# A change to a kernel

A Trainium2 kernel in Tile. Each change is traced through the code before it is run; then its result is given, and at the end why.

## The inputs

From the reference program:

~~~python
D_MODEL = 1024
BATCH = 1
SEQ = 512
DEPTH = 2
GRID_W = 64
CTX_LEN = 256
N_MIXERS = 4
HEAD_DIM = 64
ROPE_BASE = 10000.0
RMS_EPS = 1e-6
D_FF = ((8 * D_MODEL // 3 + 255) // 256) * 256
N_MOD = 6
DA_HEADS = D_MODEL // (2 * HEAD_DIM)
DA_VDIM = 2 * HEAD_DIM
Q_BLOCK = 128
SC_WIDTH = 3
WA_HEADS = D_MODEL // HEAD_DIM
WA_KV_HEADS = 4
WINDOW = 128
W_BLOCK = WINDOW
HG_EXPAND = 128
HG_HEADS = D_MODEL // HG_EXPAND
HG_DK = HG_EXPAND
HG_DV = D_MODEL // HG_HEADS
HG_FDIM = HG_HEADS * HG_DK
CHUNK = 64
kernel_name = 'hybrid_interleaved_diffusion_block'
_drawn_inputs = setup_inputs
def setup_inputs(seed: int = 0) -> dict:
    key = jax.random.key(seed)
    keys = jax.random.split(key, 32)
    counter = [0]
    def nrm(shape, scale):
        k = keys[counter[0]]
        counter[0] += 1
        return jax.random.normal(k, shape, jnp.float32) * scale
    D, F = D_MODEL, D_FF
    nA, nB, nC, nD = n_layers_of(0), n_layers_of(1), n_layers_of(2), n_layers_of(3)
    wa_cols = (WA_HEADS + 2 * WA_KV_HEADS) * HEAD_DIM
    return {
        'x': nrm((BATCH, SEQ, D), 1.0),
        'c': nrm((BATCH, D), 1.0),
        'ctx': nrm((BATCH, CTX_LEN, D), 1.0),
        'c_ctx': nrm((D,), 1.0),
        'ada_w': nrm((DEPTH, D, N_MOD * D), 0.5 * D ** -0.5),
        'ada_b': nrm((DEPTH, N_MOD * D), 0.02),
        'norm1_g': 1.0 + nrm((DEPTH, D), 0.02),
        'norm2_g': 1.0 + nrm((DEPTH, D), 0.02),
        'ffn_w_in': nrm((DEPTH, D, 2 * F), D ** -0.5),
        'ffn_w_out': nrm((DEPTH, F, D), F ** -0.5),
        'final_g': 1.0 + nrm((D,), 0.02),
        'da_wqkv': nrm((nA, D, 3 * D), D ** -0.5),
        'da_lambda': nrm((nA, 4, HEAD_DIM), 0.1),
        'da_subln_g': 1.0 + nrm((nA, DA_VDIM), 0.02),
        'da_wo': nrm((nA, D, D), D ** -0.5),
        'sc_w_in': nrm((nB, D, 3 * D), D ** -0.5),
        'sc_conv_w': nrm((nB, SC_WIDTH, D), SC_WIDTH ** -0.5),
        'sc_w_out': nrm((nB, D, D), D ** -0.5),
        'wa_wqkv': nrm((nC, D, wa_cols), D ** -0.5),
        'wa_sinks': nrm((nC, WA_HEADS), 0.5),
        'wa_wo': nrm((nC, WA_HEADS * HEAD_DIM, D), D ** -0.5),
        'hg_w_in': nrm((nD, D, 5 * D), D ** -0.5),
        'hg_lb': nrm((2, DEPTH, HG_FDIM), 0.1),
        'hg_gnorm_g': 1.0 + nrm((nD, HG_DV), 0.02),
        'hg_wo': nrm((nD, D, D), D ** -0.5),
    }
def setup_inputs(seed=0):
    import zlib
    import numpy as np
    out = dict(_drawn_inputs(seed))
    spreads = {}
    factors = {'norm1_g': 4.739,
     'norm2_g': 6.482,
     'final_g': 2.941,
     'da_lambda': 4.038,
     'da_subln_g': 8.0}
    for name, (base, spread) in spreads.items():
        noise = np.random.default_rng([zlib.crc32(name.encode()), seed]).standard_normal(out[name].shape)
        drawn = base * np.exp(spread * noise) if base else spread * noise
        out[name] = jnp.asarray(drawn.astype(out[name].dtype))
    for name, factor in factors.items():
        out[name] = (out[name] * factor).astype(out[name].dtype)
    return out
~~~

## The kernel

This version passes the check below. Parts that the changes do not touch are left out, as marked.

~~~python
import math
from contextlib import ExitStack
import numpy as np
import concourse.bass as bass
import concourse.tile as tile
from concourse import mybir
from concourse.masks import make_identity
from concourse._compat import with_exitstack
F32 = mybir.dt.float32
F32R = mybir.dt.float32r
AF = mybir.ActivationFunctionType
ALU = mybir.AluOpType
AX = mybir.AxisListType
PSUM = bass.MemoryType.PSUM
P = 128
EPS = 1e-6
SWAP = [i ^ 16 for i in range(32)]
LAM_INIT = 0.8 - 0.6 * math.exp(-0.3 * 0)
@with_exitstack
def block_kernel(
    es: ExitStack,
    tc: tile.TileContext,
# ... lines 23 to 25 left out
):
    nc = tc.nc
    T = x.shape[1]
    C = ctx.shape[1]
    D = x.shape[2]
    F = ffn_w_out.shape[1]
    DB, FB, TB, CB = D // P, F // P, T // P, C // P
    KV = T + C
    KB = KV // P
    NH = D // P
    HD = 64
    H2 = T // 2
    halves = ((0, H2), (H2, T))
    const = es.enter_context(tc.tile_pool(name="const", bufs=1))
    wp, nw = tc.alloc_tile_pool(name="wp", bufs=3), 3
    def split(hi, lo, src):
        nc.scalar.copy(hi, src)
        nc.vector.tensor_tensor(lo, src, hi.bitcast(F32), op=ALU.subtract)
    def split_w(raw, w, name, dst=None):
        hi, lo = dst or (
            wp.tile([P, 1024], F32R, tag=f"w{n}", bufs=nw, name=f"w{n}_{name}") for n in ("hi", "lo")
        )
        split(hi[:, :w], lo[:, :w], raw[:, :w])
        return hi, lo
    def load_w(src, name, dst=None):
        n, ncol = src.shape[0] // P, src.shape[1]
        w = n * ncol
        raw = wp.tile([P, 1024], F32, tag="raw", name=f"raw_{name}")
        nc.sync.dma_start(
            raw[:, :w].rearrange("p (k c) -> p k c", c=ncol),
            src.rearrange("(k p) c -> p k c", p=P),
        )
        return tuple(
            t[:, :w].rearrange("p (k c) -> p k c", c=ncol) for t in split_w(raw, w, name, dst)
        )
    def mm3(ps, sh, sl, mh, ml, start, stop):
        nc.tensor.matmul(ps, sh, mh, start=start, stop=False)
        nc.tensor.matmul(ps, sh, ml, start=False, stop=False)
        nc.tensor.matmul(ps, sl, mh, start=False, stop=stop)
    def gemm_block(ps, ws, mov):
        n, k = len(mov), 0
        for wh, wl in ws:
            for i in range(wh.shape[1]):
                mm3(ps, wh[:, i, :], wl[:, i, :], mov[k][0], mov[k][1], k == 0, k == n - 1)
                k += 1
    def cut(mov, a, b):
        return [(h[:, a:b], l[:, a:b]) for h, l in mov]
    ident = const.tile([P, P], F32, name="ident")
    make_identity(nc, ident)
    ones_f = const.tile([P, P], F32, name="ones_f")
    nc.vector.memset(ones_f, 1.0)
    ones_r = const.tile([P, P], F32R, name="ones_r")
    nc.vector.tensor_copy(ones_r, ones_f)
    const.tile([P, 128], F32, name="pad")
    mhalf = const.tile([P, 8], F32, name="mhalf")
    nc.vector.memset(mhalf, -0.5)
    edge = tc.alloc_tile_pool(name="edge", bufs=1, side="right")
    edge.tile([P, 248], F32, name="edge")
    h_pool = tc.alloc_tile_pool(name="hp", bufs=1, side="right")
    ap1 = tc.alloc_tile_pool(name="ap", bufs=2)
    ap2 = tc.alloc_tile_pool(name="ap2", bufs=2)
    psB = tc.alloc_tile_pool(name="psB", bufs=2, space=PSUM)
    early = ("ada", "araw", "qt", "kt", "rcos", "rsin", "sw", "rt")
    class ap:
        @staticmethod
        def tile(shape, dtype, tag, **kw):
            return (ap2 if tag in early else ap1).tile(shape, dtype, tag=tag, **kw)
    for tag, n, bufs in (
        [(f"Or{h}", 512, 1) for h in range(NH)] + [("qs0", 1024, 2), ("qs1", 1024, 2)]
        + [("e", 768, 3), ("pth", 768, 3), ("ptl", 768, 3), ("ks0", 768, 2), ("ks1", 768, 2)]
        + [(f"v{p}{t}", 256, 2) for t in range(KB) for p in "hl"]
        + [("sq", 512, 1), ("dg1", 512, 1)]
        + [(t, 4, 2) for t in ("sv", "sr", "rh", "rl")] + [(t, 4, 3) for t in ("rr", "mx")] + [("ss", 8, 2), ("den", 8, 2)]
# ... lines 99 to 101 left out
    ):
        ap.tile([P, n], F32, tag=tag, bufs=bufs, name=f"place_{tag}")
    hx = [(h_pool.tile([P, T], F32R, name=f"hh{k}"), h_pool.tile([P, T], F32R, name=f"hl{k}"))
          for k in range(DB)]
    hc = [(h_pool.tile([P, C], F32R, name=f"ch{k}"), h_pool.tile([P, C], F32R, name=f"cl{k}"))
          for k in range(DB)]
    xt_dram = nc.dram_tensor("xt_spill", [DB, P, T], F32, kind="Internal").ap()
    rows = lambda v: v.rearrange("(j p) -> j p", p=P)
    st1, st2 = (ap.tile([P, P], F32, tag=t, name=n) for t, n in (("ks1", "st1"), ("ks1", "st2")))
# ... lines 111 to 114 left out
    nc.sync.dma_start(st1[16:64, :], rows(ada_b[0]))
    nc.sync.dma_start(st1[64:72, :], rows(norm1_g[0]))
    def load_ada0(k, hf):
        raw = wp.tile([P, 1024], F32, tag="raw", name=f"raw_a{k}_{hf}")
        rv = raw.rearrange("p (k s c) -> p k s c", s=2, c=P)
        for s in range(2):
            nc.sync.dma_start(
                rv[:, :, s, :],
                ada_w[0, hf * 512:(hf + 1) * 512, s * D + k * P:s * D + (k + 1) * P]
                .rearrange("(k p) c -> p k c", p=P),
            )
        return raw
    def nat(src, t, tag, bufs, name):
        n = ap.tile([P, D], F32, tag=tag, bufs=bufs, name=name)
        nc.sync.dma_start(n, src[0, t * P:(t + 1) * P, :])
        return n
    raws0 = [load_ada0(0, 0)]
    xn = [nat(x, t, tag, bufs, f"xn{t}")
          for t, (tag, bufs) in enumerate((("ada", 1), ("qt", 1), ("qs0", 2), ("qs0", 2)))]
    raws0.append(load_ada0(0, 1))
    cn = [nat(ctx, t, "qs1", 2, f"cn{t}") for t in range(CB)]
    def to_columns(st, name):
        v = const.tile([P, P], F32, name=name)
        pv = psB.tile([P, 512], F32, tag="pt", name=f"ps_{name}")[:, :P]
        nc.tensor.transpose(pv, st, ident)
        nc.vector.tensor_copy(v, pv)
        return v
    V1 = to_columns(st1, "V1")
    sil = const.tile([P, 2, DB], F32, name="sil")
    nc.scalar.activation(sil.rearrange("p a b -> p (a b)"), V1[:, 0:16], AF.Silu)
    cst = const.tile([P, DB, 32], F32, name="cst")
    nc.vector.memset(cst, 0.0)
    nc.vector.tensor_copy(cst[:, :, 0:2], sil.rearrange("p a b -> p b a"))
    pick = const.tile([P, 2], F32, name="pick")
# ... lines 149 to 151 left out
    mod = [const.tile([P, 48], F32, name=f"mod{l}") for l in range(2)]
    def spread(r, n, tag, name):
        ps = psB.tile([P, 512], F32, tag=tag, name=f"spr{name}")[:, :n * P]
        for t in range(n):
            nc.tensor.transpose(ps[:, t * P:(t + 1) * P], r[:, t:t + 1].to_broadcast([P, P]), ident)
        return ps
    def nat_rstd(src, tag, name):
        nb = len(src)
        ss = ap.tile([P, 8], F32, tag="ss", name=f"ss{name}")
        for t in range(nb):
            for f in range(2):
                junk = ap.tile([P, 512], F32, tag="sq", bufs=1, name=f"junk{name}")
                nc.scalar.activation(
                    junk, src[t][:, f * 512:(f + 1) * 512], AF.Square,
                    accum_out=ss[:, t + 4 * f:t + 4 * f + 1],
                )
        v = ap.tile([P, 4], F32, tag="sv", name=f"sv{name}")[:, :nb]
        nc.vector.tensor_tensor(v, ss[:, :nb], ss[:, 4:4 + nb], op=ALU.add)
        nc.vector.tensor_scalar(v, v, 1.0 / D, EPS, op0=ALU.mult, op1=ALU.add)
        r = ap.tile([P, 4], F32, tag="sr", name=f"sr{name}")[:, :nb]
        nc.gpsimd.tensor_tensor(r, v, mhalf[:, :nb], op=ALU.pow)
        ps = spread(r, nb, "pt", name)
        o = ap.tile([P, 512], F32, tag=tag, bufs=2 if tag == "ks0" else 1, name=f"rs{name}")[:, :nb * P]
        nc.vector.tensor_copy(o, ps)
        return o
    def norm_apply(pool, tag, dst, src, rstd, a, b, n):
        t = pool.tile([P, 512], F32, tag=tag, name="na")[:, :n]
        nc.vector.scalar_tensor_tensor(t, src, a, rstd, op0=ALU.mult, op1=ALU.mult)
        nc.scalar.activation(dst[0], t, AF.Identity, bias=b)
        return nc.vector.scalar_tensor_tensor(
            dst[1], t, b, dst[0].bitcast(F32), op0=ALU.add, op1=ALU.subtract
        )
    m0 = const.tile([P, DB, 2, 2], F32, name="m0")
    A0 = const.tile([P, DB, 2], F32, name="A0")
    bias0 = V1[:, 16:32].rearrange("p (s k) -> p k s", s=2)
    def ada0(k, raws):
        pm = psB.tile([P, 512], F32, tag="pt", name=f"pm{k}")[:, 0:256]
        for hf in range(2):
            for i in range(4):
                nc.tensor.matmul(
                    pm[32 * i:32 * i + 32, :], cst[:, 4 * hf + i, :], raws[hf][:, i * 256:(i + 1) * 256],
                    start=(hf == 0), stop=(hf == 1),
                )
        mr = ap.tile([P, 256], F32, tag="dg1", bufs=1, name=f"mr{k}")
        nc.scalar.copy(mr, pm)
        pt = psB.tile([P, 512], F32, tag="pt", name=f"pmt{k}")[:, :4].rearrange("p (s m) -> p s m", s=2)
        for s in range(2):
            nc.tensor.matmul(pt[:, s, :], mr[:, s * P:(s + 1) * P], pick, start=True, stop=True)
        nc.vector.tensor_tensor(
            m0[:, k], pt, bias0[:, k, :, None].to_broadcast([P, 2, 2]), op=ALU.add
        )
        nc.vector.tensor_scalar(
            A0[:, k], m0[:, k, 1], 1.0, V1[:, 64 + k:65 + k], op0=ALU.add, op1=ALU.mult
        )
    XT0 = [ap.tile([P, T], F32, tag=f"Or{k}", bufs=1, name=f"XT{k}") for k in range(DB)]
    rx = nat_rstd(xn, "sw", "x")
    for k in range(0, DB, 2):
        pt = psB.tile([P, 2, T], F32, tag="S", name=f"ptx{k}")
        for a in range(2):
            for t in range(TB):
                nc.tensor.transpose(pt[:, a, t * P:(t + 1) * P], xn[t][:, (k + a) * P:(k + a + 1) * P], ident)
            nc.vector.tensor_copy(XT0[k + a], pt[:, a, :])
        if k == 0:
            ada0(0, raws0)
    rc = nat_rstd(cn, "ks0", "c")
    ctt = [ap.tile([P, 4, C], F32, tag="araw", name=f"ct{i}") for i in range(2)]
    CT = [ctt[k // 4][:, k % 4, :] for k in range(DB)]
    for i in range(2):
        pt = psB.tile([P, 4, C], F32, tag="S", name=f"ptc{i}")
        for a in range(4):
            k = 4 * i + a
            for t in range(CB):
                nc.tensor.transpose(pt[:, a, t * P:(t + 1) * P], cn[t][:, k * P:(k + 1) * P], ident)
        for a in (0, 2):
            nc.scalar.copy(ctt[i][:, a:a + 2, :], pt[:, a:a + 2, :])
    vps = [psB.tile([P, 1024], F32, tag="S", name=f"vps{i}") for i in range(2)]
    qps = psB.tile([P, 512], F32, tag="acc", name="qps")
    kps = psB.tile([P, 512], F32, tag="acc", name="kps")
    kcps = vps[1][:, 512:768]
    for k in range(DB):
        raws = raws0 if k == 0 else [load_ada0(k, hf) for hf in range(2)]
        raw = ap.tile([P, 512], F32, tag="e", bufs=3, name=f"raw_w0_{k}")
        qkv = da_wqkv[0, k * P:(k + 1) * P, :].rearrange("p (s c) -> p s c", s=3)
        nc.sync.dma_start(raw[:, 0:256].rearrange("p (s c) -> p s c", s=2), qkv[:, 0:2, 0:P])
        last_w = nc.sync.dma_start(raw[:, 256:512], qkv[:, 2, 0:256])
        if k:
            ada0(k, raws)
        norm_apply(ap, "rt", hx[k], XT0[k], rx, A0[:, k, 0:1], m0[:, k, 0, 0:1], T)
        wh = ap.tile([P, 512], F32R, tag="pth", bufs=3, name=f"w0h_{k}")
        wl = ap.tile([P, 512], F32R, tag="ptl", bufs=3, name=f"w0l_{k}")
        nc.scalar.copy(wh, raw)
        nc.vector.tensor_tensor(wl, raw, wh.bitcast(F32), op=ALU.subtract)
        for t in range(TB):
            mm3(
                vps[0][:, t * 256:(t + 1) * 256],
                hx[k][0][:, t * P:(t + 1) * P], hx[k][1][:, t * P:(t + 1) * P],
                wh[:, 256:512], wl[:, 256:512], k == 0 and t % 2 == 0, k == DB - 1 and t % 2 == 1,
            )
        for o, ps in ((0, qps), (P, kps)):
            mm3(ps, wh[:, o:o + P], wl[:, o:o + P], hx[k][0], hx[k][1], k == 0, k == DB - 1)
        norm_apply(ap, "rt", hc[k], CT[k], rc, A0[:, k, 1:2], m0[:, k, 0, 1:2], C)
        for t in range(CB):
            mm3(
                vps[1][:, t * 256:(t + 1) * 256],
                hc[k][0][:, t * P:(t + 1) * P], hc[k][1][:, t * P:(t + 1) * P],
                wh[:, 256:512], wl[:, 256:512], k == 0 and t % 2 == 0, k == DB - 1 and t % 2 == 1,
            )
        mm3(kcps, wh[:, P:2 * P], wl[:, P:2 * P], hc[k][0], hc[k][1], k == 0, k == DB - 1)
    rcos = ap.tile([P, T], F32, tag="rcos", name="rcos", bufs=1)
    rsin = ap.tile([P, T], F32, tag="rsin", name="rsin", bufs=1)
    nc.sync.dma_start(rcos, rope_cos)
    rsw = ap.tile([P, T], F32, tag="sw", name="rsw", bufs=1)
    nc.sync.dma_start(rsw, rope_sin)
    nc.vector.stream_shuffle(rsin, rsw, SWAP)
    lamr = ap.tile([P, 4, HD], F32, tag="sq", name="lamr", bufs=1)
    nc.sync.dma_start(
        lamr.rearrange("p a b -> p (a b)"),
        da_lambda.rearrange("o a b -> o (a b)").to_broadcast([P, 4 * HD]),
    )
    with tc.issue_after(last_w.ins):
        for k in range(DB):
            nc.sync.dma_start(xt_dram[k], XT0[k])
    nc.sync.dma_start(st2[0:48, :], rows(ada_b[1]))
    nc.sync.dma_start(st2[48:56, :], rows(norm1_g[1]))
    for l in range(2):
        nc.sync.dma_start(st2[56 + 8 * l:64 + 8 * l, :], rows(norm2_g[l]))
    for j in range(3):
        nc.sync.dma_start(st2[72 + 8 * j:80 + 8 * j, :], rows(sc_conv_w[0, j]))
    nc.sync.dma_start(st2[96:97, :], da_subln_g)
# ... lines 281 to 285 left out
    gsub = const.tile([P, 1], F32, name="gsub")
    nc.vector.tensor_scalar(gsub, V2[:, 96:97], (1.0 - LAM_INIT) * math.sqrt(P), None, op0=ALU.mult)
    nlam = const.tile([P, 1], F32, name="nlam")
    ld = ap.tile([P, 2], F32, tag="ld", name="ld", bufs=1)
# ... lines 290 to 295 left out
    def ada_steps(l, j, pool, ps_pool, spread_sum):
        acc = pool.tile([P, D], F32, tag="ada", bufs=1, name=f"ada{l}_{j}")
        for k in range(DB):
            raw = pool.tile([P, D], F32, tag="araw", name=f"araw{l}_{j}_{k}")
            nc.sync.dma_start(raw, ada_w[l, k * P:(k + 1) * P, j * D:(j + 1) * D])
            s = sil[:, 0, k:k + 1]
            if k == 0:
                nc.vector.tensor_scalar(acc, raw, s, None, op0=ALU.mult)
            else:
                nc.vector.scalar_tensor_tensor(acc, raw, s, acc, op0=ALU.mult, op1=ALU.add)
            if k < DB - 1:
                yield
        m = mod[l][:, 8 * j:8 * j + 8]
        if not spread_sum:
            ps = ps_pool.tile([P, 512], F32, tag="acc", name=f"pada{l}_{j}")[:, :DB]
            for k in range(DB):
                nc.tensor.matmul(
                    ps[:, k:k + 1], acc[:, k * P:(k + 1) * P], ones_f[:, 0:1], start=True, stop=True
                )
            nc.vector.tensor_tensor(m, ps, adab[l][:, 8 * j:8 * j + 8], op=ALU.add)
            yield
            return
        hi, lo = (pool.tile([P, D], F32R, tag="araw", name=f"ada{n}{l}_{j}") for n in "hl")
        split(hi, lo, acc)
        yield
        for hf in range(2):
            ps = ps_pool.tile([P, 512], F32, tag="pada", bufs=1, name=f"pada{l}_{j}_{hf}")
            for i, w in enumerate((hi, lo)):
                nc.tensor.matmul(ps, ones_r, w[:, hf * 512:(hf + 1) * 512], start=(i == 0), stop=(i == 1))
            d = acc[:, hf * 512:(hf + 1) * 512].rearrange("p (a b) -> p a b", b=P)
            nc.vector.tensor_tensor(
                d, ps.rearrange("p (a b) -> p a b", b=P), ident[:, None, :].to_broadcast([P, 4, P]),
                op=ALU.mult,
            )
            yield
        nc.vector.reduce_sum(out=m, in_=acc.rearrange("p (a b) -> p a b", b=P), axis=AX.X)
        nc.vector.tensor_tensor(m, m, adab[l][:, 8 * j:8 * j + 8], op=ALU.add)
        yield
    def steps(*gens):
        for g in gens:
            yield from g
    On = [None] * NH
    later = []
    def rope(ps, tmp, name):
        r = ap.tile([P, T], F32, tag="rt", name=f"rt{name}")
        b = ap.tile([P, T], F32, tag="sw", bufs=1, name=f"sw{name}")
        nc.vector.tensor_tensor(b, ps, rsin, op=ALU.mult)
        nc.vector.tensor_tensor(r, ps, rcos, op=ALU.mult)
        nc.vector.stream_shuffle(tmp, b, SWAP)
        nc.vector.tensor_tensor(r, r, tmp, op=ALU.add)
        return r
    def halves_to(dst, src, both):
        for m in range(2):
            s = src[64 * m:64 * m + 64]
            for d in range(2):
                o = dst[m][64 * d:64 * d + 64]
                nc.sync.dma_start(o.bitcast(F32), s if both else s[:, d, :])
    def finish_q(h, ps):
        qt = ap.tile([P, 2, T], F32, tag="qt", bufs=1, name=f"qt{h}")
        r = rope(ps, qt[:, 1, :], f"q{h}")
        nc.scalar.activation(qt[:, 0, :].bitcast(F32R), r, AF.Copy, scale=HD ** -0.5)
        nc.vector.scalar_tensor_tensor(
            qt[:, 1, :].bitcast(F32R), r, HD ** -0.5, qt[:, 0, :], op0=ALU.mult, op1=ALU.subtract
        )
        q = [ap.tile([P, 2, T], F32R, tag=f"qs{m}", name=f"qs{h}_{m}") for m in range(2)]
        halves_to(q, qt, True)
        return q
    def finish_k(h, ps, psc):
        kt = ap.tile([P, 2, KV], F32, tag="kt", bufs=1, name=f"kt{h}")
        r = rope(ps, kt[:, 1, :T], f"k{h}")
        split(kt[:, 0, T:].bitcast(F32R), kt[:, 1, T:].bitcast(F32R), psc)
        split(kt[:, 0, :T].bitcast(F32R), kt[:, 1, :T].bitcast(F32R), r)
        ks = [ap.tile([P, KV], F32R, tag=f"ks{m}", name=f"ks{h}_{m}") for m in range(2)]
        halves_to(ks, kt, False)
        return ks
    def finish_v(g, t, ps):
        v = ap.tile([P, 256], F32, tag=f"vh{t}", name=f"v{g}_{t}")
        nc.scalar.copy(v, ps)
        return v
    def v_load(g):
        cols = slice(2 * D + 256 * g, 2 * D + 256 * (g + 1))
        return [load_w(da_wqkv[0, a * 512:(a + 1) * 512, cols], f"wv{g}_{a}") for a in range(2)]
    def v_tile(g, t, ws):
        src, o = (hx, t * P) if t < TB else (hc, (t - TB) * P)
        ps = psB.tile([P, 512], F32, tag="acc", name=f"psv{g}_{t}")[:, :256]
        for k in range(DB):
            wh, wl = ws[k // 4]
            mm3(
                ps, src[k][0][:, o:o + P], src[k][1][:, o:o + P], wh[:, k % 4, :], wl[:, k % 4, :],
                k == 0, k == DB - 1,
            )
        return finish_v(g, t, ps)
    V, Q, K = {}, {}, {}
    XT, O = [], []
    NA = NH - 3
    def proj_qk_steps(h):
# ... lines 392 to 394 left out
        ps = psB.tile([P, 512], F32, tag="acc", name=f"psq{h}")
# ... lines 396 to 398 left out
        ps = psB.tile([P, 512], F32, tag="acc", name=f"psk{h}")
        gemm_block(ps, [wk], hx)
        psc = psB.tile([P, 512], F32, tag="acc", name=f"pskc{h}")[:, :C]
# ... lines 402 to 404 left out
    def proj_v_steps(g, ts):
        ws = v_load(g)
        yield
        for t in ts:
            V.setdefault(g, []).append(v_tile(g, t, ws))
            yield
    def attend(h, between, after=None):
        q, ks, vs = Q[h], K[h], V[h // 2]
        vc = slice((h % 2) * P, (h % 2) * P + P)
        O = ap.tile([P, T], F32, tag=f"Or{h}", bufs=1, name=f"O{h}")
        den = ap.tile([P, 2, TB], F32, tag="den", name=f"den{h}")
        for pr in range(2):
            pts = []
            for kh in range(2):
                pts.append(ap.tile([P, 3, 256], F32, tag="pth", bufs=3, name=f"pth{h}_{pr}_{kh}"))
            for s in range(2):
                qb = 2 * pr + s
                e = []
                mx = ap.tile([P, 2], F32, tag="mx", bufs=3, name=f"mx{h}_{qb}")
                for m in range(2):
                    S = psB.tile([P, 1024], F32, tag="S", name=f"S{h}_{qb}_{m}")
# ... lines 426 to 434 left out
                    em = ap.tile([P, KV], F32, tag="e", bufs=3, name=f"e{h}_{qb}_{m}")
# ... lines 436 to 439 left out
                rr = ap.tile([P, 1], F32, tag="rr", bufs=3, name=f"rr{h}_{qb}")
# ... lines 441 to 443 left out
                for kh in range(2):
                    pt = psB.tile([P, 512], F32, tag="pt", name=f"pt{h}_{qb}_{kh}")[:, :3 * P]
# ... lines 446 to 449 left out
                    nc.scalar.copy(pts[kh][:, :, cs], pt.rearrange("p (k c) -> p k c", c=P))
                between()
            po = psB.tile([P, 512], F32, tag="pt", name=f"po{h}_{pr}")[:, :256]
            for k in range(KB):
                nc.tensor.matmul(po, vs[k][:, vc], pts[k // 3][:, k % 3, :], start=(k == 0), stop=(k == KB - 1))
# ... lines 455 to 461 left out
    def subnorm(h, den, t0, t1):
        n = t1 - t0
        O = On[h][:, t0 * P:t1 * P]
        sq = ap.tile([P, T], F32, tag="sq", bufs=1, name=f"sq{h}")[:, :n * P]
        nc.scalar.activation(sq, O, AF.Square)
        ps = psB.tile([P, 512], F32, tag="pt", name=f"pq{h}")[:, :n]
# ... lines 468 to 471 left out
        v = ap.tile([P, 4], F32, tag="sv", name=f"sv{h}")[:, :n]
        nc.vector.tensor_tensor(v, den[:, 0, t0:t1], den[:, 0, t0:t1], op=ALU.mult)
        nc.vector.scalar_tensor_tensor(v, v, EPS * P, ps, op0=ALU.mult, op1=ALU.add)
        r = ap.tile([P, 4], F32, tag="sr", name=f"sr{h}")[:, :n]
# ... lines 476 to 479 left out
    V[0] = [finish_v(0, t, vps[t // TB][:, (t % TB) * 256:(t % TB + 1) * 256]) for t in range(KB)]
    Q[0] = finish_q(0, qps)
    K[0] = finish_k(0, kps, kcps)
    adas = steps(*(ada_steps(0, j, ap, psB, False) for j in (2, 3, 4)))
    def norm_half(pool, ps_pool, l, A, jsh, dst, a, b, on_pe=False):
        n = b - a
        pn = ps_pool.tile([P, 512], F32, tag="acc", name="pn")[:, :n]
        if not on_pe:
            acc = pool.tile([P, H2], F32, tag="nacc", name="nacc")
        for k in range(DB):
            if k == 0 and not on_pe:
                nc.scalar.activation(acc, XT[k][:, a:b], AF.Square)
                continue
            sq = pool.tile([P, H2], F32, tag="nsqp" if on_pe else "nsq", name="nsq", bufs=4 if on_pe else 2)
            nc.scalar.activation(sq, XT[k][:, a:b], AF.Square)
            if on_pe:
                nc.tensor.matmul(pn, ones_f, sq, start=(k == 0), stop=(k == DB - 1))
            elif k < DB - 1:
                nc.gpsimd.tensor_tensor(acc, acc, sq, op=ALU.add)
        if not on_pe:
            nc.tensor.matmul(pn, ones_f, acc, start=True, stop=False)
            nc.tensor.matmul(pn, ones_f, sq, start=False, stop=True)
        rs = pool.tile([P, H2], F32, tag="nrs", name="nrs")
        nc.scalar.activation(rs, pn, AF.Sqrt, scale=1.0 / D, bias=EPS)
        nc.vector.reciprocal(rs, rs)
        for k in range(DB):
            hi, lo = dst[k][0][:, a:b], dst[k][1][:, a:b]
            ga, sh = A[:, k:k + 1], mod[l][:, 8 * jsh + k:8 * jsh + k + 1]
            if k % 2 == 0:
                ins = norm_apply(pool, "t0", (hi, lo), XT[k][:, a:b], rs, ga, sh, n)
            else:
                t = pool.tile([P, 512], F32, tag="t1", name="nb")[:, :n]
                nc.gpsimd.tensor_tensor(t, XT[k][:, a:b], rs, op=ALU.mult)
                nc.scalar.activation(t, t, AF.Identity, scale=ga, bias=sh)
                nc.scalar.copy(hi, t)
                nc.gpsimd.tensor_tensor(lo, t, hi.bitcast(F32), op=ALU.subtract)
        return ins
    def norm_gain(l, gains, jsh):
        A = const.tile([P, DB], F32, name=f"A{l}_{jsh}")
        nc.vector.scalar_tensor_tensor(
            A, mod[l][:, 8 * jsh + 8:8 * jsh + 16], 1.0, gains, op0=ALU.add, op1=ALU.mult
        )
        return A
    def new_h(pool, name):
        return [(pool.tile([P, T], F32R, name=f"{name}h{k}"), pool.tile([P, T], F32R, name=f"{name}l{k}"))
                for k in range(DB)]
    def residual(ps, k, l, j, a, b):
        g = mod[l][:, 8 * j + k:8 * j + k + 1]
        nc.vector.scalar_tensor_tensor(XT[k][:, a:b], ps, g, XT[k][:, a:b], op0=ALU.mult, op1=ALU.add)
    pools = []
    def pair(pool, i, name):
        t = pool.tile([P, 2, T], F32R, tag=f"o{i}", name=name)
        return t[:, 0, :], t[:, 1, :]
    def wo_steps():
        h_pool.release()
        for nm in ("xtp", "op"):
            pools.append(tc.alloc_tile_pool(name=nm, bufs=1, side="right", reuse_waits="tile"))
        for k in range(DB):
            XT.append(pools[0].tile([P, T], F32, name=f"XR{k}"))
# ... lines 539 to 546 left out
        for k in range(DB):
            nxt = load_w(da_wo[0, :NA * P, P * (k + 1):P * (k + 2)], f"woa{k + 1}") if k + 1 < DB else None
            ps = psB.tile([P, 512], F32, tag="acc", name=f"poa{k}")
# ... lines 550 to 554 left out
    def wo_rest(pool, a, b):
        for k in range(DB):
            cs = slice(k * P, (k + 1) * P)
            ps = pool.tile([P, 512], F32, tag="acc", name=f"pob{k}_{a}")[:, :b - a]
            gemm_block(ps, [(wh[:, :, cs], wl[:, :, cs]) for wh, wl in wob], cut(O[NA:], a, b))
            residual(ps, k, 0, 2, a, b)
            if k == a == 0:
                sqrt_ahead(k)
    wo = wo_steps()
    done = object()
    for h in range(NH):
# ... lines 566 to 571 left out
        if h == NH - 2:
            todo += [adas] * 27 + [wo] * 6
        def last(pr, den):
            if pr == 0:
                for i in range(NA, h):
                    split(O[i][0], O[i][1], On[i])
            def run():
                yield from subnorm(h, den, 2 * pr, 2 * pr + 2)
                a, b = halves[pr]
                split(O[h][0][:, a:b], O[h][1][:, a:b], On[h][:, a:b])
# ... lines 582 to 588 left out
        def between():
            next(adas, None)
            if later and next(later[0], done) is done:
                later.pop(0)
        if h == NH - 1:
            ap2.release()
            h2_pool = tc.alloc_tile_pool(name="h2p", bufs=1, side="right", reuse_waits="tile")
# ... lines 596 to 599 left out
    for _ in wo:
        pass
    dum = const.tile([P, 1], F32, name="dum")
    def sqrt_ahead(k):
        nc.scalar.activation(dum, XT[k][:, 0:1], AF.Sqrt, scale=0.0)
    wob += [load_w(da_wo[0, h * P:(h + 1) * P, :], f"wob{h}") for h in range(NA, NH)]
    wo_rest(psB, *halves[0])
    A = norm_gain(0, n2g[0], 3)
    class beside:
        names = {"nacc": ["vh0"], "nsq": ["vh1", "vh2"], "nrs": ["vh3"], "t0": ["vl0", "vl1"], "t1": ["vl2", "vl3"]}
        @staticmethod
        def tile(shape, dtype, tag, **kw):
            tags = beside.names[tag]
            tags.append(tags.pop(0))
            return ap1.tile([shape[0], H2], dtype, tag=tags[-1], **kw)
    win = load_w(ffn_w_in[0, :, 0:P], "f0_0_0", [
        pools[1].tile([P, 1024], F32R, tag=f"o{m}", name=f"win_{m}") for m in range(2)
# ... lines 617 to 622 left out
    wp, nw = es.enter_context(tc.tile_pool(name="wp2", bufs=3, reuse_waits="tile")), 4
    psC = es.enter_context(tc.tile_pool(name="psC", bufs=7, space=PSUM, reuse_waits="tile"))
    lp = es.enter_context(tc.tile_pool(name="lp", bufs=2, reuse_waits="tile"))
    def out_gemm(src, mov, l, j, nlast, ps_pool, name, after):
        nk = len(mov)
        last = []
        for k in range(DB):
# ... lines 630 to 634 left out
            ps = ps_pool.tile([P, 512], F32, tag="acc", name=f"po_{name}{k}")
# ... lines 636 to 639 left out
        for a, b in halves:
            for k, ws in last:
                ps = ps_pool.tile([P, 512], F32, tag="acc", name=f"po_{name}{k}_{a}")[:, :b - a]
# ... lines 643 to 645 left out
    def ffn_in(l, pool, ps_pool, U, hs, extra):
        for k0, k1 in [(0, 2)] + [(k, k + 1) for k in range(2, FB)]:
# ... lines 648 to 652 left out
            for a, b in halves if k0 == 0 else ((0, T),):
                n = b - a
                mov = cut(hs, a, b)
                for k in range(k0, k1):
                    pa = ps_pool.tile([P, 512], F32, tag="acc", name=f"pa{k}")[:, :n]
                    gemm_block(pa, [ws[k - k0][0]], mov)
                    pb = ps_pool.tile([P, 512], F32, tag="acc", name=f"pb{k}")[:, :n]
                    gemm_block(pb, [ws[k - k0][1]], mov)
                    s = pool.tile([P, 512], F32, tag="t0", name="sl")[:, :n]
                    nc.scalar.activation(s, pa, AF.Silu)
                    u = pool.tile([P, 512], F32, tag="t1", name="uu")[:, :n]
# ... lines 664 to 669 left out
        for _ in extra or ():
            pass
    def new_u(pool, l, n):
        return [(pool.tile([P, T], F32R, name=f"uh{l}_{k}"), pool.tile([P, T], F32R, name=f"ul{l}_{k}"))
                for k in range(n)]
    wo_rest(psC, *halves[1])
    normed = norm_half(lp, psC, 0, A, 3, hs, *halves[1], on_pe=True)
    up = tc.alloc_tile_pool(name="up0", bufs=1, reuse_waits="tile")
    U = new_u(up, 0, FB - NH) + [
# ... lines 679 to 682 left out
    h1_pool = tc.alloc_tile_pool(name="h1p", bufs=1, side="right", reuse_waits="tile")
    hs = new_h(h1_pool, "h1")
    A = norm_gain(1, n1g[1], 0)
    out_gemm(ffn_w_out[0], U, 0, 5, 1, psC, "fo0_", lambda a, b: norm_half(lp, psC, 1, A, 0, hs, a, b))
    up.release()
    yp = tc.alloc_tile_pool(name="yp", bufs=1, reuse_waits="tile")
    Y = new_h(yp, "y")
    for k in range(DB):
        ws = [(nm, load_w(sc_w_in[0, :, o + P * k:o + P * (k + 1)], f"sc{nm}{k}"))
              for nm, o in (("c", D), ("u", 2 * D), ("b", 0))]
        pss = {nm: psC.tile([P, 512], F32, tag="acc", name=f"ps{nm}{k}") for nm, _ in ws}
# ... lines 694 to 696 left out
        cg = lp.tile([P, T], F32, tag="t0", name="cg")
        nc.scalar.copy(cg, pss["c"])
        z = lp.tile([P, T], F32, tag="t1", name="z")
        nc.vector.tensor_tensor(z, cg, pss["u"], op=ALU.mult)
        v = lp.tile([P, T], F32, tag="t0", name="cv")
# ... lines 702 to 712 left out
    h3_pool = tc.alloc_tile_pool(name="h3p", bufs=1, side="right", reuse_waits="tile")
# ... lines 714 to 717 left out
    up = tc.alloc_tile_pool(name="up1", bufs=1, reuse_waits="tile")
    U = new_u(up, 1, FB)
    ffn_in(1, lp, psC, U, hs3, None)
    h3_pool.release()
    fp = tc.alloc_tile_pool(name="fp", bufs=1, side="right", reuse_waits="tile")
    gf = fp.tile([P, D], F32, name="gf")
    nc.sync.dma_start(gf, final_g[None, :].to_broadcast([P, D]))
    on = [fp.tile([P, D], F32, name=f"on{t}") for t in range(TB)]
    fs = fp.tile([P, TB, 4], F32, name="fs")
    parts = ((0, 4), (4, 7), (7, 8))
    def gather(t, j):
        k0, k1 = parts[j]
        n = (k1 - k0) * P
        pt = psC.tile([P, 512], F32, tag="acc", name=f"ptf{t}_{j}")[:, :n]
        for k in range(k0, k1):
            nc.tensor.transpose(pt[:, (k - k0) * P:(k - k0 + 1) * P], XT[k][:, t * P:(t + 1) * P], ident)
        junk = fp.tile([P, 512], F32, tag="junk", bufs=2, name="fjunk")[:, :n]
        nc.scalar.activation(junk, pt, AF.Square, accum_out=fs[:, t, j:j + 1])
        nc.vector.tensor_tensor(on[t][:, k0 * P:k1 * P], pt, gf[:, k0 * P:k1 * P], op=ALU.mult)
    def finish(a, b):
# ... lines 738 to 744 left out
        s = fp.tile([P, 2], F32, tag=f"s{a}", name=f"s{a}")
# ... lines 746 to 759 left out
_INS = ['x', 'c', 'ctx', 'c_ctx', 'ada_w', 'ada_b', 'norm1_g', 'norm2_g', 'ffn_w_in', 'ffn_w_out',
        'final_g', 'da_wqkv', 'da_lambda', 'da_subln_g', 'da_wo', 'sc_w_in', 'sc_conv_w', 'sc_w_out']
def _rope_tables(n_tokens, head_dim=64, grid_w=64, base=10000.0):
    f32 = np.float32
    half = head_dim // 2
    inv = (f32(1.0) / (f32(base) ** (np.arange(0, half, 2, dtype=f32) / f32(half)))).astype(f32)
    t = np.arange(n_tokens)
    pos = np.stack([(t // grid_w).astype(f32), (t % grid_w).astype(f32)])
    ang = (pos[:, None, :] * inv[None, :, None]).astype(f32)
    cos, sin = np.cos(ang).astype(f32), np.sin(ang).astype(f32)
    c = np.stack([cos, cos], axis=1).reshape(head_dim, n_tokens)
    s = np.stack([-sin, sin], axis=1).reshape(head_dim, n_tokens)
    return np.ascontiguousarray(np.tile(c, (2, 1))), np.ascontiguousarray(np.tile(s, (2, 1)))
def kernel(**inputs):
# ... lines 774 to 777 left out
    def given(name, a):
        arrays[f"in_{name}_dram"] = a
        args.append(
            nc.dram_tensor(f"in_{name}_dram", a.shape, mybir.dt.from_np(a.dtype), kind="ExternalInput").ap()
        )
# ... lines 783 to 788 left out
    args.append(nc.dram_tensor("out_0_dram", shape, F32, kind="ExternalOutput").ap())
# ... lines 790 to 794 left out
~~~

## The check

Each version is built for the chip and then run in the instruction-level simulator with its race detector on. The run must end, and the outputs must be finite and agree with the reference within bounds. A version can fail by a data race, a semaphore race, a deadlock, NaN or inf, wrong values, a read of memory that it has not written, or a refusal by the build. The simulator fills memory that was never written with NaN and refuses most reads of bytes that still belong to an earlier tile. Tile gives a tile its slot at its first write; tiles of one tag take their slots in the order in which the code first writes them, while other ready work may be reordered; a deadlock over slots is found when the kernel is built.

## Change 1, to the kernel above

~~~diff
--- before.py
+++ after.py
@@ -114,8 +114,9 @@
     nc.sync.dma_start(st1[8:16, :], rows(c_ctx))
     nc.sync.dma_start(st1[16:64, :], rows(ada_b[0]))
     nc.sync.dma_start(st1[64:72, :], rows(norm1_g[0]))
-    def load_ada0(k, hf):
-        raw = wp.tile([P, 1024], F32, tag="raw", name=f"raw_a{k}_{hf}")
+    def load_ada0(i):
+        k, hf = divmod(i, 2)
+        raw = wp.tile([P, 1024], F32, tag=("raw", "whi", "wlo")[i % 3], bufs=nw, name=f"raw_a{k}_{hf}")
         rv = raw.rearrange("p (k s c) -> p k s c", s=2, c=P)
         for s in range(2):
             nc.sync.dma_start(
@@ -124,15 +125,29 @@
                 .rearrange("(k p) c -> p k c", p=P),
             )
         return raw
+    def load_w0(k):
+        raw = ap.tile([P, 512], F32, tag="e", bufs=3, name=f"raw_w0_{k}")
+        qkv = da_wqkv[0, k * P:(k + 1) * P, :].rearrange("p (s c) -> p s c", s=3)
+        nc.sync.dma_start(raw[:, 0:256].rearrange("p (s c) -> p s c", s=2), qkv[:, 0:2, 0:P])
+        return raw, nc.sync.dma_start(raw[:, 256:512], qkv[:, 2, 0:256])
     def nat(src, t, tag, bufs, name):
         n = ap.tile([P, D], F32, tag=tag, bufs=bufs, name=name)
         nc.sync.dma_start(n, src[0, t * P:(t + 1) * P, :])
         return n
-    raws0 = [load_ada0(0, 0)]
+    fixed = ExitStack()
+    fixed.enter_context(tc.manual_schedule(engines={
+        mybir.EngineType.PE, mybir.EngineType.DVE, mybir.EngineType.Activation, mybir.EngineType.SP
+    }))
     xn = [nat(x, t, tag, bufs, f"xn{t}")
           for t, (tag, bufs) in enumerate((("ada", 1), ("qt", 1), ("qs0", 2), ("qs0", 2)))]
-    raws0.append(load_ada0(0, 1))
+    raws, raw0 = [], []
+    for k in range(2):
+        raws += [load_ada0(2 * k), load_ada0(2 * k + 1)]
+        raw0.append(load_w0(k))
     cn = [nat(ctx, t, "qs1", 2, f"cn{t}") for t in range(CB)]
+    raws += [load_ada0(4), load_ada0(5)]
+    raw0.append(load_w0(2))
+    raws += [load_ada0(i) for i in range(6, 9)]
     def to_columns(st, name):
         v = const.tile([P, P], F32, name=name)
         pv = psB.tile([P, 512], F32, tag="pt", name=f"ps_{name}")[:, :P]
@@ -155,21 +170,21 @@
         for t in range(n):
             nc.tensor.transpose(ps[:, t * P:(t + 1) * P], r[:, t:t + 1].to_broadcast([P, P]), ident)
         return ps
-    def nat_rstd(src, tag, name):
-        nb = len(src)
-        ss = ap.tile([P, 8], F32, tag="ss", name=f"ss{name}")
-        for t in range(nb):
-            for f in range(2):
-                junk = ap.tile([P, 512], F32, tag="sq", bufs=1, name=f"junk{name}")
-                nc.scalar.activation(
-                    junk, src[t][:, f * 512:(f + 1) * 512], AF.Square,
-                    accum_out=ss[:, t + 4 * f:t + 4 * f + 1],
-                )
+    def squares(src, t, ss, name):
+        for f in range(2):
+            junk = ap.tile([P, 512], F32, tag="sq", bufs=1, name=f"junk{name}")
+            nc.scalar.activation(
+                junk, src[t][:, f * 512:(f + 1) * 512], AF.Square,
+                accum_out=ss[:, t + 4 * f:t + 4 * f + 1],
+            )
+    def rstd_of(ss, nb, name):
         v = ap.tile([P, 4], F32, tag="sv", name=f"sv{name}")[:, :nb]
         nc.vector.tensor_tensor(v, ss[:, :nb], ss[:, 4:4 + nb], op=ALU.add)
         nc.vector.tensor_scalar(v, v, 1.0 / D, EPS, op0=ALU.mult, op1=ALU.add)
         r = ap.tile([P, 4], F32, tag="sr", name=f"sr{name}")[:, :nb]
         nc.gpsimd.tensor_tensor(r, v, mhalf[:, :nb], op=ALU.pow)
+        return r
+    def spread_out(r, nb, tag, name):
         ps = spread(r, nb, "pt", name)
         o = ap.tile([P, 512], F32, tag=tag, bufs=2 if tag == "ks0" else 1, name=f"rs{name}")[:, :nb * P]
         nc.vector.tensor_copy(o, ps)
@@ -184,16 +199,20 @@
     m0 = const.tile([P, DB, 2, 2], F32, name="m0")
     A0 = const.tile([P, DB, 2], F32, name="A0")
     bias0 = V1[:, 16:32].rearrange("p (s k) -> p k s", s=2)
-    def ada0(k, raws):
+    def ada0_sums(k):
         pm = psB.tile([P, 512], F32, tag="pt", name=f"pm{k}")[:, 0:256]
         for hf in range(2):
             for i in range(4):
                 nc.tensor.matmul(
-                    pm[32 * i:32 * i + 32, :], cst[:, 4 * hf + i, :], raws[hf][:, i * 256:(i + 1) * 256],
+                    pm[32 * i:32 * i + 32, :], cst[:, 4 * hf + i, :], raws[2 * k + hf][:, i * 256:(i + 1) * 256],
                     start=(hf == 0), stop=(hf == 1),
                 )
         mr = ap.tile([P, 256], F32, tag="dg1", bufs=1, name=f"mr{k}")
         nc.scalar.copy(mr, pm)
+        while len(raws) < min(2 * k + 11, 2 * DB):
+            raws.append(load_ada0(len(raws)))
+        return mr
+    def ada0_columns(k, mr):
         pt = psB.tile([P, 512], F32, tag="pt", name=f"pmt{k}")[:, :4].rearrange("p (s m) -> p s m", s=2)
         for s in range(2):
             nc.tensor.matmul(pt[:, s, :], mr[:, s * P:(s + 1) * P], pick, start=True, stop=True)
@@ -203,81 +222,123 @@
         nc.vector.tensor_scalar(
             A0[:, k], m0[:, k, 1], 1.0, V1[:, 64 + k:65 + k], op0=ALU.add, op1=ALU.mult
         )
+    W0 = {}
+    def split_w0(k):
+        raw, W0[k, "dma"] = raw0[k]
+        wh = ap.tile([P, 512], F32R, tag="pth", bufs=3, name=f"w0h_{k}")
+        wl = ap.tile([P, 512], F32R, tag="ptl", bufs=3, name=f"w0l_{k}")
+        split(wh, wl, raw)
+        W0[k] = wh, wl
+        if len(raw0) < DB and k:
+            raw0.append(load_w0(len(raw0)))
+    def values(ps, h, t, k):
+        wh, wl = W0[k]
+        mm3(
+            ps[:, t * 256:(t + 1) * 256], h[k][0][:, t * P:(t + 1) * P], h[k][1][:, t * P:(t + 1) * P],
+            wh[:, 256:512], wl[:, 256:512], k == 0 and t % 2 == 0, k == DB - 1 and t % 2 == 1,
+        )
+    def columns(k, o, ps, h):
+        wh, wl = W0[k]
+        mm3(ps, wh[:, o:o + P], wl[:, o:o + P], h[k][0], h[k][1], k == 0, k == DB - 1)
+    def latent(k):
+        norm_apply(ap, "rt", hx[k], XT0[k], rx, A0[:, k, 0:1], m0[:, k, 0, 0:1], T)
+    def context(k):
+        norm_apply(ap, "rt", hc[k], CT[k], rc, A0[:, k, 1:2], m0[:, k, 0, 1:2], C)
+    def context_products(k):
+        for t in range(CB):
+            values(vps[1], hc, t, k)
+        columns(k, P, kcps, hc)
     XT0 = [ap.tile([P, T], F32, tag=f"Or{k}", bufs=1, name=f"XT{k}") for k in range(DB)]
-    rx = nat_rstd(xn, "sw", "x")
-    for k in range(0, DB, 2):
-        pt = psB.tile([P, 2, T], F32, tag="S", name=f"ptx{k}")
-        for a in range(2):
-            for t in range(TB):
-                nc.tensor.transpose(pt[:, a, t * P:(t + 1) * P], xn[t][:, (k + a) * P:(k + a + 1) * P], ident)
-            nc.vector.tensor_copy(XT0[k + a], pt[:, a, :])
-        if k == 0:
-            ada0(0, raws0)
-    rc = nat_rstd(cn, "ks0", "c")
+    ptx = []
+    for i in range(2):
+        pt = psB.tile([P, 2, T], F32, tag="S", name=f"ptx{i}")
+        ptx += [pt[:, 0, :], pt[:, 1, :]]
+    ptx += [psB.tile([P, T], F32, tag=t, name=f"ptx{t}{i}") for t in ("acc", "pt") for i in range(2)]
+    ssx, ssc = (ap.tile([P, 8], F32, tag="ss", name=f"ss{n}") for n in "xc")
+    for t in range(TB):
+        squares(xn, t, ssx, "x")
+        for k in (6, 7, 0, 1, 2, 3, 4, 5):
+            nc.tensor.transpose(ptx[k][:, t * P:(t + 1) * P], xn[t][:, k * P:(k + 1) * P], ident)
+    nc.vector.tensor_copy(XT0[6], ptx[6])
+    nc.vector.tensor_copy(XT0[0], ptx[0])
+    r = rstd_of(ssx, TB, "x")
+    for k in (2, 4):
+        nc.vector.tensor_copy(XT0[k], ptx[k])
+    for k in (7, 1, 3, 5):
+        nc.scalar.copy(XT0[k], ptx[k])
+    rx = spread_out(r, TB, "sw", "x")
+    split_w0(0)
+    mr = ada0_sums(0)
+    ada0_columns(0, mr)
+    latent(0)
     ctt = [ap.tile([P, 4, C], F32, tag="araw", name=f"ct{i}") for i in range(2)]
     CT = [ctt[k // 4][:, k % 4, :] for k in range(DB)]
-    for i in range(2):
-        pt = psB.tile([P, 4, C], F32, tag="S", name=f"ptc{i}")
-        for a in range(4):
-            k = 4 * i + a
-            for t in range(CB):
-                nc.tensor.transpose(pt[:, a, t * P:(t + 1) * P], cn[t][:, k * P:(k + 1) * P], ident)
-        for a in (0, 2):
-            nc.scalar.copy(ctt[i][:, a:a + 2, :], pt[:, a:a + 2, :])
     vps = [psB.tile([P, 1024], F32, tag="S", name=f"vps{i}") for i in range(2)]
     qps = psB.tile([P, 512], F32, tag="acc", name="qps")
     kps = psB.tile([P, 512], F32, tag="acc", name="kps")
     kcps = vps[1][:, 512:768]
+    ptc = vps[1].rearrange("p (a c) -> p a c", c=C)
+    LAG = 2
     for k in range(DB):
-        raws = raws0 if k == 0 else [load_ada0(k, hf) for hf in range(2)]
-        raw = ap.tile([P, 512], F32, tag="e", bufs=3, name=f"raw_w0_{k}")
-        qkv = da_wqkv[0, k * P:(k + 1) * P, :].rearrange("p (s c) -> p s c", s=3)
-        nc.sync.dma_start(raw[:, 0:256].rearrange("p (s c) -> p s c", s=2), qkv[:, 0:2, 0:P])
-        last_w = nc.sync.dma_start(raw[:, 256:512], qkv[:, 2, 0:256])
-        if k:
-            ada0(k, raws)
-        norm_apply(ap, "rt", hx[k], XT0[k], rx, A0[:, k, 0:1], m0[:, k, 0, 0:1], T)
-        wh = ap.tile([P, 512], F32R, tag="pth", bufs=3, name=f"w0h_{k}")
-        wl = ap.tile([P, 512], F32R, tag="ptl", bufs=3, name=f"w0l_{k}")
-        nc.scalar.copy(wh, raw)
-        nc.vector.tensor_tensor(wl, raw, wh.bitcast(F32), op=ALU.subtract)
+        if k + 1 < DB:
+            split_w0(k + 1)
+        mr = ada0_sums(k + 1) if k + 1 < DB and k != 1 else None
         for t in range(TB):
-            mm3(
-                vps[0][:, t * 256:(t + 1) * 256],
-                hx[k][0][:, t * P:(t + 1) * P], hx[k][1][:, t * P:(t + 1) * P],
-                wh[:, 256:512], wl[:, 256:512], k == 0 and t % 2 == 0, k == DB - 1 and t % 2 == 1,
-            )
+            values(vps[0], hx, t, k)
+        if mr is not None:
+            ada0_columns(k + 1, mr)
+            latent(k + 1)
         for o, ps in ((0, qps), (P, kps)):
-            mm3(ps, wh[:, o:o + P], wl[:, o:o + P], hx[k][0], hx[k][1], k == 0, k == DB - 1)
-        norm_apply(ap, "rt", hc[k], CT[k], rc, A0[:, k, 1:2], m0[:, k, 0, 1:2], C)
-        for t in range(CB):
-            mm3(
-                vps[1][:, t * 256:(t + 1) * 256],
-                hc[k][0][:, t * P:(t + 1) * P], hc[k][1][:, t * P:(t + 1) * P],
-                wh[:, 256:512], wl[:, 256:512], k == 0 and t % 2 == 0, k == DB - 1 and t % 2 == 1,
-            )
-        mm3(kcps, wh[:, P:2 * P], wl[:, P:2 * P], hc[k][0], hc[k][1], k == 0, k == DB - 1)
-    rcos = ap.tile([P, T], F32, tag="rcos", name="rcos", bufs=1)
-    rsin = ap.tile([P, T], F32, tag="rsin", name="rsin", bufs=1)
-    nc.sync.dma_start(rcos, rope_cos)
-    rsw = ap.tile([P, T], F32, tag="sw", name="rsw", bufs=1)
-    nc.sync.dma_start(rsw, rope_sin)
-    nc.vector.stream_shuffle(rsin, rsw, SWAP)
-    lamr = ap.tile([P, 4, HD], F32, tag="sq", name="lamr", bufs=1)
-    nc.sync.dma_start(
-        lamr.rearrange("p a b -> p (a b)"),
-        da_lambda.rearrange("o a b -> o (a b)").to_broadcast([P, 4 * HD]),
-    )
+            columns(k, o, ps, hx)
+        if k == 0:
+            squares(cn, 0, ssc, "c")
+            squares(cn, 1, ssc, "c")
+            r = rstd_of(ssc, CB, "c")
+        if k == 1:
+            for i in range(2):
+                for a in range(4):
+                    for t in range(CB):
+                        nc.tensor.transpose(
+                            ptc[:, a, t * P:(t + 1) * P], cn[t][:, (4 * i + a) * P:(4 * i + a + 1) * P], ident
+                        )
+                for a in (0, 2):
+                    nc.scalar.copy(ctt[i][:, a:a + 2, :], ptc[:, a:a + 2, :])
+                if i == 0:
+                    mr = ada0_sums(k + 1)
+            rc = spread_out(r, CB, "ks0", "c")
+            ada0_columns(k + 1, mr)
+            latent(k + 1)
+            context(0)
+        if k >= LAG:
+            context_products(k - LAG)
+            context(k - LAG + 1)
+    for k in range(DB - LAG, DB):
+        context_products(k)
+        if k + 1 < DB:
+            context(k + 1)
+    last_w = W0[DB - 1, "dma"]
+    fixed.close()
     with tc.issue_after(last_w.ins):
+        rcos = ap.tile([P, T], F32, tag="rcos", name="rcos", bufs=1)
+        rsin = ap.tile([P, T], F32, tag="rsin", name="rsin", bufs=1)
+        nc.sync.dma_start(rcos, rope_cos)
+        rsw = ap.tile([P, T], F32, tag="sw", name="rsw", bufs=1)
+        nc.sync.dma_start(rsw, rope_sin)
+        lamr = ap.tile([P, 4, HD], F32, tag="sq", name="lamr", bufs=1)
+        nc.sync.dma_start(
+            lamr.rearrange("p a b -> p (a b)"),
+            da_lambda.rearrange("o a b -> o (a b)").to_broadcast([P, 4 * HD]),
+        )
         for k in range(DB):
             nc.sync.dma_start(xt_dram[k], XT0[k])
-    nc.sync.dma_start(st2[0:48, :], rows(ada_b[1]))
-    nc.sync.dma_start(st2[48:56, :], rows(norm1_g[1]))
-    for l in range(2):
-        nc.sync.dma_start(st2[56 + 8 * l:64 + 8 * l, :], rows(norm2_g[l]))
-    for j in range(3):
-        nc.sync.dma_start(st2[72 + 8 * j:80 + 8 * j, :], rows(sc_conv_w[0, j]))
-    nc.sync.dma_start(st2[96:97, :], da_subln_g)
+        nc.sync.dma_start(st2[0:48, :], rows(ada_b[1]))
+        nc.sync.dma_start(st2[48:56, :], rows(norm1_g[1]))
+        for l in range(2):
+            nc.sync.dma_start(st2[56 + 8 * l:64 + 8 * l, :], rows(norm2_g[l]))
+        for j in range(3):
+            nc.sync.dma_start(st2[72 + 8 * j:80 + 8 * j, :], rows(sc_conv_w[0, j]))
+        nc.sync.dma_start(st2[96:97, :], da_subln_g)
+    nc.vector.stream_shuffle(rsin, rsw, SWAP)
     V2 = to_columns(st2, "V2")
     adab = [V1[:, 16:64], V2[:, 0:48]]
     n1g = [V1[:, 64:72], V2[:, 48:56]]
@@ -369,9 +430,10 @@
         halves_to(ks, kt, False)
         return ks
     def finish_v(g, t, ps):
-        v = ap.tile([P, 256], F32, tag=f"vh{t}", name=f"v{g}_{t}")
-        nc.scalar.copy(v, ps)
-        return v
+        vh = ap.tile([P, 256], F32R, tag=f"vh{t}", name=f"vh{g}_{t}")
+        vl = ap.tile([P, 256], F32R, tag=f"vl{t}", name=f"vl{g}_{t}")
+        split(vh, vl, ps)
+        return vh, vl
     def v_load(g):
         cols = slice(2 * D + 256 * g, 2 * D + 256 * (g + 1))
         return [load_w(da_wqkv[0, a * 512:(a + 1) * 512, cols], f"wv{g}_{a}") for a in range(2)]
@@ -416,7 +478,10 @@
         for pr in range(2):
             pts = []
             for kh in range(2):
-                pts.append(ap.tile([P, 3, 256], F32, tag="pth", bufs=3, name=f"pth{h}_{pr}_{kh}"))
+                pts.append(
+                    (ap.tile([P, 3, 256], F32R, tag="pth", bufs=3, name=f"pth{h}_{pr}_{kh}"),
+                     ap.tile([P, 3, 256], F32R, tag="ptl", bufs=3, name=f"ptl{h}_{pr}_{kh}"))
+                )
             for s in range(2):
                 qb = 2 * pr + s
                 e = []
@@ -447,11 +512,12 @@
                         k = 3 * kh + i
                         nc.tensor.transpose(pt[:, i * P:(i + 1) * P], e[0][:, k * P:(k + 1) * P], ident)
                     cs = slice(s * P, (s + 1) * P)
-                    nc.scalar.copy(pts[kh][:, :, cs], pt.rearrange("p (k c) -> p k c", c=P))
+                    split(pts[kh][0][:, :, cs], pts[kh][1][:, :, cs], pt.rearrange("p (k c) -> p k c", c=P))
                 between()
             po = psB.tile([P, 512], F32, tag="pt", name=f"po{h}_{pr}")[:, :256]
             for k in range(KB):
-                nc.tensor.matmul(po, vs[k][:, vc], pts[k // 3][:, k % 3, :], start=(k == 0), stop=(k == KB - 1))
+                ph, pl = pts[k // 3]
+                mm3(po, vs[k][0][:, vc], vs[k][1][:, vc], ph[:, k % 3, :], pl[:, k % 3, :], k == 0, k == KB - 1)
             nc.scalar.copy(O[:, pr * 256:(pr + 1) * 256], po)
             if after:
                 On[h] = O
@@ -477,9 +543,9 @@
         yield
         rs = spread(r, n, "pt", f"o{h}_{t0}")
         nc.vector.scalar_tensor_tensor(O, O, gsub, rs, op0=ALU.mult, op1=ALU.mult)
-    V[0] = [finish_v(0, t, vps[t // TB][:, (t % TB) * 256:(t % TB + 1) * 256]) for t in range(KB)]
     Q[0] = finish_q(0, qps)
     K[0] = finish_k(0, kps, kcps)
+    V[0] = [finish_v(0, t, vps[t // TB][:, (t % TB) * 256:(t % TB + 1) * 256]) for t in range(KB)]
     adas = steps(*(ada_steps(0, j, ap, psB, False) for j in (2, 3, 4)))
     def norm_half(pool, ps_pool, l, A, jsh, dst, a, b, on_pe=False):
         n = b - a
~~~

### Trace

1. Hunks in order.
- `load_ada0(i)`: ada rows rotate over tags `raw`, `whi`, `wlo`, three slots each.
- `load_w0`: tag `e`, three slots. `manual_schedule` opens for PE, DVE, Activation and SP. The first nine ada loads and three w0 loads are issued ahead.
- `nat_rstd` is split into `squares`, `rstd_of` and `spread_out`.
- `ada0` is split into `ada0_sums` (PSUM `pt`, SBUF `dg1`, further loads) and `ada0_columns`.
- `split_w0` (tags `pth`, `ptl`, `bufs=3`), `values`, `columns`, `latent`, `context` and `context_products` are new.
- x is transposed into eight PSUM regions over `S`, `acc` and `pt`. ctx is transposed through `vps[1]`.
- The main loop runs context products `LAG = 2` behind. `fixed.close()` follows, and the later loads sit under `issue_after`.
- `finish_v` and `attend` return to hi/lo pairs with `mm3`. `V[0]` is made after `Q[0]` and `K[0]`.

2. Ada loads: could a refill be ordered before its slot's reader? Loads 0 to 8 fill nine slots. `ada0_sums(0)` reads 0 and 1, and then `while len(raws) < min(2 * k + 11, 2 * DB)` issues loads 9 and 10. Load 9 (9 % 3 = 0) takes `raw` after 0, 3, 6, so it gets load 0's slot. Load 10 takes load 1's. For k = 1, loads 11 and 12 replace 2 and 3, which were just read. For k = 3, load 15 replaces 6, and 16 is the cap. Every refill comes after its reader in code order, so the rotation is sound. `nw` is 3 throughout this part.

3. w0 raw loads, tag `e`. `split_w0(0)` reads raw0[0] and loads nothing, because `and k` is false. `split_w0(1)` then loads 3 into the slot of 0, which has already been split. `split_w0(5)` loads 7 into the slot of 4, and the length then reaches 8. `W0[7, "dma"]` exists for `last_w`. This closes.

4. x transposes. `ptx` maps 0,1 to S0; 2,3 to S1; 4,5 to the two `acc`; and 6,7 to the two `pt`. That is 2 + 2 + 1 + 1 + 1 + 1 = 8 banks, the whole of PSUM. V1's earlier `pt` tile is read by `tensor_copy(v, pv)` before the second round of the tag. Each region is copied out: 6, 0, 2, 4 on VectorE and 7, 1, 3, 5 on ScalarE. `spread_out` for x needs the slot of ptx[6], copied earlier. `ada0_sums(0)` needs the slot of ptx[7], and its ScalarE copy precedes `mr`. Both copies lie ahead of what depends on them.

5. `dg1` has one slot. `mr1` is written in trip 0 after `ada0_columns(0, mr)` read `mr0`. In trip 1, `mr2` is written inside `if i == 0` after `ada0_columns(1)` in trip 0. No reader is left behind its overwriter here.

6. Context statistics: `ssx` and `ssc` use the two `ss` slots. `ssc` is filled in trip 0, and `rc` appears in trip 1 before `context(0)`. `ptc` aliases `vps[1]`, and its transposes in trip 1 precede `context_products(0)` in trip 2, whose first matmul has start set. The values are written before they are read.

7. `pth` and `ptl` rotation: is the reader of w0 slice j ahead of the writer of slice j + 3? The writer is `split_w0(k + 1)`, the first statement of trip k. The readers of slice j are `values` and `columns` in trip j, and `context_products(j)`, called by `if k >= LAG: context_products(k - LAG)` at the end of trip j + 2.
- Before the loop: `split_w0(0)` fills slot 0.
- Trip 0: `split_w0(1)` fills slot 1.
- Trip 1: `split_w0(2)` fills slot 2. `context(0)` makes hc[0], but no context product is issued, since 1 < 2.
- Trip 2: `split_w0(3)` wants slot 0, which holds slice 0. `context_products(0)` still has to read it through `wh, wl = W0[k]`, and that call stands at the end of the same trip.
A slot is freed only after all accessors of its tile. Thus the ScalarE copy in `split(wh, wl, raw)` for slice 3 waits for TensorE's `context_products(0)`.

8. Can TensorE reach `context_products(0)` while ScalarE stands there? Its code order in trip 2 is `ada0_sums(3)`, `values(vps[0], hx, t, 2)`, `ada0_columns(3, mr)`, `columns(2, ...)`, `context_products(0)`. `ada0_columns(3, mr)` is a matmul on `mr[:, s * P:(s + 1) * P]`. That `mr` is written by `nc.scalar.copy(mr, pm)` in `ada0_sums(3)`, which follows the slice 3 split on ScalarE. The cycle is:
- ScalarE `copy(w0h_3)` waits for slice 0's slot, hence for `context_products(0)`;
- `context_products(0)` stands behind `ada0_columns(3)` on TensorE;
- `ada0_columns(3)` waits for `mr3`;
- `mr3` stands behind `copy(w0h_3)` on ScalarE.

9. Can reordering break it? Without a fixed order TensorE could run `context_products(0)` before `ada0_columns(3)`, since hc[0] and w0 slice 0 are ready. Yet `fixed.enter_context(tc.manual_schedule(engines={...}))` names PE and Activation and is closed only after the loop. By its name and argument it holds these engines to code order. The builder's exact treatment is not printed. ScalarE's queue is strict FIFO, as the Trainium skill's PSUM page states, so nothing in silicon passes the blocked copy. `wl` has the same conflict on VectorE, as `ptl` also has three slots.

10. Does a fourth slot exist? The placing list gives `("pth", 768, 3), ("ptl", 768, 3)`, and both tile calls say `bufs=3`. The placing tiles are never written, so they hold no slot. Three slots serve slices k-2, k-1, k and k+1 in trip k: four live tiles. The count stays one short.

11. Remaining places. The tail `range(6, 8)` issues products 6, context 7, products 7, so every slice is covered once. `rcos`, `rsw` and `lamr` are loaded before `stream_shuffle`. `finish_v` writes both `vh` and `vl`, with slots in the placing list for h and l. `attend` writes both parts of each pair before `mm3`; its other lines are partly left out. `subnorm`, `proj_qk_steps` and `wo_steps` are partly left out too, and nothing here rests on them.

12. Weighing: the slot cycle in trip 2 is certain once the named engines keep code order, and it is found at build time, ahead of any simulated value. No other fault was found. The forecast is that the build should report a deadlock over the `pth`/`ptl` slots, at the split of slice 3 against the context product of slice 0.

Verdict before the run: it deadlocks (chance of passing: 6 in 100).

### Result

The version deadlocked.

~~~text
DeadlockException: Deadlock detected!
Tile araw0_2_0_980 (needed by I-981, InstDMACopy from kernel.py::361) is waiting for a slot of tag 'araw' of pool 'ap2' (bufs=2); all of that tag's slots are held by ct0_354, ct1_355.
Tile raw_w0_6_569 (needed by I-570, InstDMACopy from kernel.py::131) is waiting for a slot of tag 'e' of pool 'ap' (bufs=3); all of that tag's slots are held by raw_w0_3_364, raw_w0_4_428, raw_w0_5_508.
Tile raw_wq1_1135 (needed by I-1136, InstDMACopy from kernel.py::54) is waiting for a slot of tag 'raw' of pool 'wp' (bufs=3); all of that tag's slots are held by raw_a4_1_339, raw_a6_0_381, raw_a7_1_522.
Tile w0h_3_504 (needed by I-506, InstTensorCopy from kernel.py::42) is waiting for a slot of tag 'pth' of pool 'ap' (bufs=3); all of that tag's slots are held by w0h_0_324, w0h_1_360, w0h_2_424.
If the tiles on a line above must be live at the same time, raise bufs= for their tag or give some of them another tag.
  line 856, in kernel: with tile.TileContext(nc, schedule_with_timeline_sim=True) as tc:
~~~

## Trying a fix

Steps 7, 8 and 10 found it: `w0h_3_504` waits for a `pth` slot held by `w0h_0_324`, `w0h_1_360` and `w0h_2_424`. The `e`, `raw` and `araw` lines follow from that stall. `LAG = 1` makes slices k-1, k and k+1 suffice, without enlarging the placed tags.

~~~diff
--- before.py
+++ after.py
@@ -279,5 +279,5 @@
     kcps = vps[1][:, 512:768]
     ptc = vps[1].rearrange("p (a c) -> p a c", c=C)
-    LAG = 2
+    LAG = 1
     for k in range(DB):
         if k + 1 < DB:
~~~

`context_products(0)` now ends trip 1, before `split_w0(3)` opens trip 2; the same holds for each later reuse. In trip 1 `context(0)` and both `ptc` copies already precede it, and `context(1)` has its gains from trip 0. The tail issues only product 7, so all eight slices are covered once. Space is unchanged. The remaining risk is a fault after `fixed.close()` or in left-out lines that the deadlock hid. Chance of passing: 85 in 100.

The patched version passed the check.

The patch cures the fault: `context_products(k - 1)` now reads its slice a trip before that slot is rewritten. The patched version passed; it was not run on a chip. It gives up one trip of the context lag. Untested: keeping `LAG = 2` with the products ahead of `split_w0(k + 1)`. In the forecast, "both `ptc` copies" is miscounted: the loops over `i` and `a` make four, all before that product. Nor does that product quite end trip 1, since `context(1)` follows it.

## Why change 1 failed

A slot is released only after all accessors of its tile, which comes from Tile's behaviour together with the message. Where the named engines keep code order, a writer may therefore not wait for a reader that its own later work must let through. That `manual_schedule` keeps this order is inferred from its name and this result. Before the change, each slice's context products stood in its own trip, ahead of the next slice's write in code order.

On a chip. The build stops while the instructions are being ordered, so no program exists and nothing reaches a chip.

The trace in hindsight. The forecast was right. Step 7 decided it by running trips 0 to 2, step 8 closed the loop through `mr`, and step 10 counted the live tiles; these hold. Step 9 rested on a guess about how `manual_schedule` orders the named engines; the deadlock supports it. The claim in step 9 that `wl` has the same conflict is false. With a free `pth` slot, the write of `w0l_3` on VectorE would wait for `context_products(0)`, but nothing that TensorE needs before that product stands behind this write: `mr3` comes from ScalarE, and `hx[2]` and `hc[0]` are finished in trip 1. So `ptl` alone closes no cycle, and the message has no `ptl` line. The pass of the patched version, which changes only the lag, agrees with the count in step 10.

To carry over. When a software-pipelined loop delays a reader by LAG trips under a fixed engine order, count the slices live at the first write of each trip against `bufs`, and follow whether the writer's engine must advance before the delayed reader can run.
